# A change to a kernel

A Trainium2 kernel in Tile. Each change is traced through the code before it is run; then its result is given, and at the end why.

## The inputs

From the reference program:

~~~python
D_MODEL = 1024
BATCH = 1
SEQ = 1024
DEPTH = 1
CHUNK = 128
GM_GROUPS = 8
GM_WIDTH = 512
GM_GROUP_DIM = GM_WIDTH // GM_GROUPS
N_HEADS = 8
N_KV_HEADS = 2
HEAD_DIM = 64
Q_PER_KV = N_HEADS // N_KV_HEADS
Q_WIDTH = N_HEADS * HEAD_DIM
KV_WIDTH = N_KV_HEADS * HEAD_DIM
WINDOW = 128
BLOCK = 128
N_BRANCH = 2
D_FF = ((-(-8 * D_MODEL // 3) + 255) // 256) * 256
IN_WIDTH = 2 * GM_WIDTH + Q_WIDTH + 2 * KV_WIDTH + N_BRANCH * D_MODEL
N_MOD = 6
EPS = 1e-6
NEG_INF = -1e30
kernel_name = "hybrid_gmlp_swa_alibi_adaln_encoder"
_drawn_inputs = setup_inputs
def setup_inputs(seed: int = 0) -> dict:
    key = jax.random.key(seed)
    ks = jax.random.split(key, 20)
    f32 = jnp.float32
    def nrm(k, shape, scale):
        return jax.random.normal(k, shape, f32) * scale
    def gain(k, shape):
        return 1.0 + 0.02 * jax.random.normal(k, shape, f32)
    L, D = DEPTH, D_MODEL
    return {
        "x": nrm(ks[0], (BATCH, SEQ, D), 1.0),
        "c": nrm(ks[1], (BATCH, D), 1.0),
        "w_ada": nrm(ks[2], (L, D, N_MOD * D), 0.5 * D ** -0.5),
        "b_ada": nrm(ks[3], (L, N_MOD * D), 0.02),
        "norm1_g": gain(ks[4], (L, D)),
        "w_in": nrm(ks[5], (L, D, IN_WIDTH), D ** -0.5),
        "gm_v_g": gain(ks[6], (L, GM_WIDTH)),
        "gm_w_s": nrm(ks[7], (L, GM_GROUPS, CHUNK, CHUNK), CHUNK ** -0.5),
        "gm_b_s": gain(ks[8], (L, GM_GROUPS, CHUNK)),
        "q_norm_g": gain(ks[9], (L, HEAD_DIM)),
        "k_norm_g": gain(ks[10], (L, HEAD_DIM)),
        "attn_sink": nrm(ks[11], (L, N_HEADS), 0.5),
        "w_a": nrm(ks[12], (L, GM_WIDTH, D), GM_WIDTH ** -0.5),
        "w_b": nrm(ks[13], (L, Q_WIDTH, D), Q_WIDTH ** -0.5),
        "w_o": nrm(ks[14], (L, D, D), D ** -0.5),
        "norm2_g": gain(ks[15], (L, D)),
        "w_ffn_in": nrm(ks[16], (L, D, 2 * D_FF), D ** -0.5),
        "w_ffn_out": nrm(ks[17], (L, D_FF, D), D_FF ** -0.5),
    }
def setup_inputs(seed=0):
    import zlib
    import numpy as np
    out = dict(_drawn_inputs(seed))
    spreads = {}
    factors = {'b_ada': 2.792,
     'norm1_g': 8.0,
     'gm_v_g': 8.0,
     'gm_b_s': 8.0,
     'q_norm_g': 8.0,
     'k_norm_g': 8.0,
     'attn_sink': 8.0,
     'norm2_g': 8.0}
    for name, (base, spread) in spreads.items():
        noise = np.random.default_rng([zlib.crc32(name.encode()), seed]).standard_normal(out[name].shape)
        drawn = base * np.exp(spread * noise) if base else spread * noise
        out[name] = __import__('jax').numpy.asarray(drawn.astype(out[name].dtype))
    for name, factor in factors.items():
        out[name] = (out[name] * factor).astype(out[name].dtype)
    return out
~~~

## The kernel

This version passes the check below. Parts that the changes do not touch are left out, as marked.

~~~python
from contextlib import ExitStack
import concourse.bass as bass
import concourse.tile as tile
from concourse import mybir
from concourse.masks import make_identity
from concourse._compat import with_exitstack
F32 = mybir.dt.float32
F32R = mybir.dt.float32r
BF16 = mybir.dt.bfloat16
AF = mybir.ActivationFunctionType
ALU = mybir.AluOpType
AX = mybir.AxisListType
PSUM = bass.MemoryType.PSUM
P = 128
D = 1024
S = 1024
KT = D // P
HALF = 512
NT = HALF // P
# ... lines 20 to 22 left out
HD = 64
NH = 8
# ... lines 25 to 28 left out
EPS = 1e-6
# ... lines 30 to 56 left out
):
# ... lines 58 to 70 left out
    V, A, G, T = (Engine(e) for e in (nc.vector, nc.scalar, nc.gpsimd, nc.tensor))
# ... lines 72 to 76 left out
    t2 = ctx.enter_context(pool("t2", 4))
# ... lines 78 to 83 left out
    def nm(s):
        n_names[0] += 1
        return f"{s}_{n_names[0]}"
    def mm_bank():
        return psum.tile([P, 512], F32, tag="mm", name=nm("mm"))
    def at_bank():
        return psum.tile([P, 512], F32, tag="at", name=nm("at"))
    def tmp(dt=F32):
        return t2.tile([P, 512], dt, tag="t2", name=nm("t2"))
    def stream(tag):
        return t2.tile([P, 512], F32, tag=tag, name=nm(tag), bufs=2)
    def midt(dt, shape):
        return mid.tile([P, 2048], dt, tag="mid", name=nm("mid")).rearrange(
            "p (a b) -> p a b", a=shape
        )
# ... lines 99 to 107 left out
    def sm(n, name):
        return small.tile([P, n], F32, tag=name, name=nm(name))
    def load(dst, src):
        tc.keep_in_program_order(nc.sync.dma_start(dst, src))
    def store(dst, src):
        return nc.gpsimd.dma_start(dst, src)
    def after(ins, prev):
        if prev is not None:
            tc.add_manual_dep(
                ins.ins, prev.ins.name,
                mybir.DependencyInfo(mybir.DependencyClass.NoSync, mybir.DependencyReason.DATA),
                reason="issue order")
        return ins
# ... lines 121 to 144 left out
    V.tensor_scalar(zeros, ones, 0.0, None, op0=ALU.mult)
    nhalf = const.tile([P, 16], F32, tag="nhalf", name="nhalf")
    V.memset(nhalf, -0.5)
    epsc = const.tile([P, 1], F32, tag="epsc", name="epsc")
    V.memset(epsc, EPS)
# ... lines 150 to 175 left out
    def ada_pair(k):
        r = midt(F32, 2)
# ... lines 178 to 192 left out
    x0d, x1sd, pd = rows_d(KT, "x0d"), rows_d(KT, "x1sd"), rows_d(KT, "pd", 2048)
# ... lines 194 to 197 left out
    attp = apool_ctx.enter_context(pool("attp", 6))
    silu_c = cpool.tile([P, D], F32, tag="c", name="silu_c")
    rows = apool.tile([P, GW + 2 * HD + NH], F32, tag="rows", name="rows")
    vgain, gq, gk = rows[:, :GW], rows[:, GW : GW + HD], rows[:, GW + HD : GW + 2 * HD]
    sinkb = rows[:, GW + 2 * HD :]
    gqk = apool.tile([P, HD], F32, tag="gqk", name="gqk")
    nsink = apool.tile([P, NH], F32, tag="nsink", name="nsink")
    bias = apool.tile([P, NH, 384], BF16, tag="bias", name="bias")
    def attention_constants():
        tc.keep_in_program_order(V.scalar_tensor_tensor(
            out=gqk, in0=gq, scalar=HD ** -0.5, in1=gk, op0=ALU.mult, op1=ALU.mult))
        V.tensor_scalar(nsink, sinkb, -1.0, None, op0=ALU.mult)
    def bias_base():
        d0, d1 = tmp()[:, :384], tmp()[:, :384]
        G.iota(d0, pattern=[[1, 384]], base=-P, channel_multiplier=-1,
               allow_small_or_imprecise_dtypes=True)
        V.tensor_scalar(d1, d0, -1.0, None, op0=ALU.mult)
        V.tensor_tensor(d0, d0, d1, op=ALU.max)
        V.tensor_scalar(d1, d0, float(P), NEG, op0=ALU.is_gt, op1=ALU.mult)
        return d0, d1
    def build_bias(d0, d1, heads, prev=None):
        for h in heads:
            after(V.scalar_tensor_tensor(
# ... lines 221 to 224 left out
    def open_bank(bank, one, zero):
        T.matmul(bank, zero, one.unsqueeze(1).to_broadcast([P, 4, P]), start=True, stop=False)
    def rstd(sums, n, r):
        ms = sm(5, "ms")
        V.tensor_scalar(ms[:, :n], sums, 1.0 / D, EPS, op0=ALU.mult, op1=ALU.add)
        return G.tensor_tensor(r[:, :n], ms[:, :n], nhalf[:, :n], op=ALU.pow)
    def col_rstd(ss, n, r):
        pt = at_bank()
        for i in range(n):
            T.matmul(pt[:, i : i + 1], ss[:, i * P : (i + 1) * P], ones[:, 0:1], start=True, stop=True)
        rstd(pt[:, :n], n, r)
    def spread(r, n, bc=None):
        bc = at_bank() if bc is None else bc
# ... lines 238 to 241 left out
    def ss_tile():
        return small.tile([P, 640], F32, tag="ss", name=nm("ss"), bufs=1)
    rcol = [const.tile([P, 5], F32, tag=f"rcol{i}", name=f"rcol{i}") for i in range(4)]
    def sumsq(src, first, ss, q=None):
        if first:
            A.activation(ss, src, AF.Square)
        else:
            q = tmp() if q is None else q
            A.activation(q, src, AF.Square)
# ... lines 251 to 253 left out
        V.scalar_tensor_tensor(out=dst, in0=src, scalar=mod[:, sc + k : sc + k + 1], in1=rb,
                               op0=ALU.mult, op1=ALU.mult)
        A.activation(hH, dst, AF.Identity, bias=shift)
        V.scalar_tensor_tensor(out=hL, in0=dst, scalar=shift, in1=hH.bitcast(F32),
                               op0=ALU.add, op1=ALU.subtract)
    def split(src, dh, dl, eng=None):
        A.copy(dh, src)
        (eng or V).tensor_tensor(dl, src, dh.bitcast(F32), op=ALU.subtract)
    def kv_norms(banks, n):
        ms = sm(10, "kms")
        i = 0
        for bk, w in banks:
            m = w // 256
            kk = tmp()[:, : 2 * P].rearrange("p (t c) -> p t c", c=P)
            A.activation(kk[:, :m, :], bk[:, :w].rearrange("p (t c) -> p t c", c=256)[:, :, :P],
                         AF.Square)
            V.tensor_reduce(out=ms[:, 2 * i : 2 * (i + m)],
                            in_=kk[:, :m, :].rearrange("p t (h d) -> p (t h) d", d=HD),
                            axis=AX.X, op=ALU.add)
            i += m
        V.tensor_scalar(ms[:, : 2 * n], ms[:, : 2 * n], 1.0 / HD, EPS, op0=ALU.mult, op1=ALU.add)
        r = sm(10, "krs")
        G.tensor_tensor(r[:, : 2 * n], ms[:, : 2 * n], nhalf[:, : 2 * n], op=ALU.pow)
        return r
    def v_tile(ps):
        vt = attp.tile([P, 2, P], F32R, tag="vt", name=nm("vt"), bufs=5)
        for h in range(NKV):
            split(ps[:, h * HD : (h + 1) * HD], vt[:, h, h * HD : (h + 1) * HD],
                  vt[:, h, (1 - h) * HD : (2 - h) * HD])
        return vt
    def k_scale(ps, r, kd):
        for h in range(NKV):
            V.scalar_tensor_tensor(
                out=kd[:, h, 0, :], in0=ps[:, h * HD : (h + 1) * HD], scalar=r[:, h : h + 1],
# ... lines 288 to 290 left out
    def k_transpose(i, kds):
        n = len(kds)
        pt = at_bank()
        for h in range(NKV):
            for a, kd in enumerate(kds):
                o = (h * n + a) * P
                T.transpose(pt[:, o : o + P], kd[:, h].rearrange("p a b -> p (a b)"), ident)
        src = pt[:, : NKV * n * P].rearrange("p (h t) -> p h t", h=NKV)
        cols = slice(i * P, (i + n) * P)
        A.copy(kbuf[:, 0, :, cols], src)
        V.tensor_tensor(kbuf[:, 1, :, cols], src, kbuf[:, 0, :, cols].bitcast(F32), op=ALU.subtract)
    def q_norm(q):
        qq = tmp()
        A.activation(qq, q, AF.Square)
        ms = sm(NH, "qms")
        V.tensor_reduce(out=ms, in_=qq.rearrange("p (h d) -> p h d", d=HD), axis=AX.X, op=ALU.add)
        V.tensor_scalar(ms, ms, 1.0 / HD, EPS, op0=ALU.mult, op1=ALU.add)
        r = sm(NH, "qrs")
        G.tensor_tensor(r, ms, nhalf[:, :NH], op=ALU.pow)
        return r
    def q_mult(q, r):
        q3 = q.rearrange("p (h d) -> p h d", d=HD)
        V.tensor_tensor(q3, q3, r.unsqueeze(2).to_broadcast([P, NH, HD]), op=ALU.mult)
    def q_split(q):
        q3 = q.rearrange("p (h d) -> p h d", d=HD)
        out = []
        for g in range(2):
            qg = q3[:, g * 4 : g * 4 + 4, :]
            qhl = attp.tile([P, 512], F32R, tag="pt", name=nm("qhl"), bufs=6)
            q4 = qhl.rearrange("p (h a d) -> p h a d", a=2, d=HD)
            split(qg, q4[:, :, 0, :], q4[:, :, 1, :])
            out.append(qhl)
        return out
    def q_transpose(qhls, qdst, bank=at_bank):
        for g, qhl in enumerate(qhls):
            pt = bank()
            for j in range(4):
                T.transpose(pt[:, j * P : (j + 1) * P].bitcast(F32R),
                            qhl[:, j * P : (j + 1) * P], identr)
            A.copy(qdst[:, g * 4 : g * 4 + 4, :], pt.rearrange("p (h t) -> p h t", t=P))
# ... lines 331 to 335 left out
    def scores(b, koff, kv, qs):
# ... lines 337 to 339 left out
        nmx = sm(QPK, "nmx")
        lbs = []
        for j in range(QPK):
            h = kv * QPK + j
            ps = at_bank()
            T.matmul(ps[:, :n], qs[:, h, :], kbuf[:, 0, kv, kc], start=True, stop=False)
            T.matmul(ps[:, :n], qs[:, h, :], kbuf[:, 1, kv, kc], start=False, stop=True)
            lb = attp.tile([P, 384], F32, tag="lb", name=nm("lb"), bufs=8)[:, :n]
# ... lines 348 to 352 left out
        return lbs, nmx, sm(QPK, "es")
    def exps(lbs, nmx, es, kv):
        V.tensor_tensor(es, sinkb[:, kv * QPK : (kv + 1) * QPK], nmx, op=ALU.add)
        den = sm(QPK, "den")
        for j in range(QPK):
            act[0] = after(A.activation(lbs[j], lbs[j], AF.Exp, bias=nmx[:, j : j + 1], scale=-1.0,
                                        accum_out=den[:, j : j + 1]), act[0])
        act[0] = after(A.activation(es, es, AF.Exp), act[0])
        return den
    def normalise(lbs, es, den):
        V.tensor_tensor(den, den, es, op=ALU.add)
# ... lines 364 to 366 left out
    def transposed(lbs):
        pts = []
        for c in range(0, lbs[0].shape[-1], P):
            pt = at_bank()
            for j in range(QPK):
                T.transpose(pt[:, j * P : (j + 1) * P], lbs[j][:, c : c + P], ident)
            pH = attp.tile([P, 512], F32R, tag="pt", name=nm("pH"), bufs=6)
            pL = attp.tile([P, 512], F32R, tag="pt", name=nm("pL"), bufs=6)
            split(pt, pH, pL)
            pts.append((pH, pL))
        return pts
    def values(b, koff, kv, pts, vts, i, oH, oL):
        lo = window(b, koff)[0]
        po = at_bank()
        for sb, pt in enumerate(pts):
            vt = vts[lo + sb]
            for e in range(2):
                T.matmul(po, vt[:, kv, :], pt[e], start=sb + e == 0,
                         stop=sb == len(pts) - 1 and e == 1)
        rows = slice(kv * HD, (kv + 1) * HD)
        rest = slice((1 - kv) * HD, (2 - kv) * HD)
        o = stream("xs")[rows, :]
        A.copy(o, po[rest, :])
        V.tensor_tensor(o, po[rows, :], o, op=ALU.add)
        cols = slice(i * P, (i + 1) * P)
        split(o.rearrange("p (j t) -> p j t", t=P), oH[rows, :, cols], oL[rows, :, cols], G)
    EARLY = 6
    Q = HALF
    firsts, raw2 = {}, []
    def first_unit(i):
        r = raw_unit(w_gate[EARLY - 2 + i])
        h, l = (firsts[p][:, i * UNIT : (i + 1) * UNIT] for p in range(2))
        A.copy(h, r)
        V.tensor_tensor(l, r, h.bitcast(F32), op=ALU.subtract)
# ... lines 401 to 415 left out
    def ada_load():
        if ada_queue:
            col, gain = ada_queue.pop(0)
            ada_ahead.append((col, gain, raw_unit(w_ada2[col - GT1])))
    def ada_next(more=True):
        if not ada_ahead:
            return
        col, gain, r = ada_ahead.pop(0)
# ... lines 424 to 428 left out
    def ada_half_load(tag="hs"):
        if ada_queue:
            col, gain = ada_queue.pop(0)
# ... lines 432 to 435 left out
    def ada_pair_load():
        i = ada_queue[0][0] - GT1
        t = midt(F32, 2)
        store(t, w_ada2[i : i + 2].rearrange("a p b -> p a b"))
        for j in range(2):
            col, gain = ada_queue.pop(0)
            ada_ahead.append((col, gain, t[:, j, :]))
    def ada_half(more=None, prev=None):
        if not ada_halves:
            return
        col, gain, t = ada_halves.pop(0)
        part = sm(16, "part")[:, :1]
        for i, acc_col in enumerate((acc_mod[:, col : col + 1], part)):
            after(V.scalar_tensor_tensor(out=t[i], in0=t[i], scalar=1.0,
                                         in1=silu_c[:, i * 512 : (i + 1) * 512], op0=ALU.mult,
                                         op1=ALU.mult, accum_out=acc_col), prev)
        added(acc_mod[:, col : col + 1], part)
# ... lines 453 to 460 left out
        V.tensor_tensor(dst, dst, src, op=ALU.add)
    next_x = {}
    def x_square(i):
        if i == 0:
            next_x["ms"] = sm(8, "xms")
# ... lines 466 to 468 left out
        A.activation(xk, xk, AF.Square, accum_out=next_x["ms"][:, i : i + 1])
    def x_rstd():
        m = next_x["ms"].rearrange("p (t c) -> p t c", c=2)
        s = sm(4, "xs4")
# ... lines 473 to 478 left out
    def block_load(k, name):
        if k < 4:
            if name == "b1":
                chunk[name] = stream("xs")
                after(G.tensor_tensor(chunk[name], *(x[:, k, :].bitcast(F32) for x in blk["B22"]),
# ... lines 484 to 486 left out
            store(chunk[name], (x0d if name[0] == "a" else x1sd)[4 * int(name[1]) + k])
    def block_part(name, k, src, kind, bias=None):
# ... lines 489 to 491 left out
        if bias is None:
            A.copy(h, src)
            return lambda: V.tensor_tensor(l, src, h.bitcast(F32), op=ALU.subtract)
        A.activation(h, src, AF.Identity, bias=bias)
        return lambda: V.scalar_tensor_tensor(out=l, in0=src, scalar=bias, in1=h.bitcast(F32),
                                              op0=ALU.add, op1=ALU.subtract)
    def block_sums(k, part, kinds, cast=None, last_low=None):
# ... lines 499 to 535 left out
        V.tensor_tensor(a1, b1, a1, op=ALU.subtract)
# ... lines 537 to 544 left out
    raws, gunits, acc, held = {}, {}, {}, []
# ... lines 546 to 578 left out
    GSTEP = ((0, 0, "B11", 0), (1, 0, "T3", 1), (0, 1, "B21", 0), (2, 0, "T2", 2),
             (1, 1, "T4", 1), (3, 0, "T1", 2), (2, 1, "B22", 2))
    def gate_step(d, i):
        u, part, name, b = GSTEP[i]
# ... lines 583 to 585 left out
        w, t, bank = gunits[d][u], blk[name], acc[d, b]
# ... lines 587 to 592 left out
    def gate_evict(d, i):
        bank, g, c = acc[d, GSTEP[i][3]], gate_t.get(d), base_t.get(d)
# ... lines 595 to 609 left out
    def gating(d, hf=None, out=None):
        g, b = gate_t[d], branch_t[d]
        cs = slice(0, 4) if hf is None else slice(2 * hf, 2 * hf + 2)
        V.scalar_tensor_tensor(out=g[:, cs, :], in0=g[:, cs, :], scalar=1.0, in1=b[:, cs, :],
                               op0=ALU.add, op1=ALU.mult)
# ... lines 615 to 619 left out
    def half(hf):
        base = hf * NT
        koff = 0 if hf == 0 else NT - 1
        if hf == 0:
            in_order[0] = True
            xts = [midt(F32, 4) for _ in range(2)]
            xt = [xts[k // 4][:, k % 4, :] for k in range(KT)]
# ... lines 627 to 636 left out
            wq0, wu0 = (wpool.tile([P, UNIT], F32, tag="raw", name=nm("raw")) for _ in range(2))
            load(wq0[:, :512], w_q[0][:, :512])
            load(wu0[:, :512], w_u[0][:, :512])
            qps = [mm_bank() for _ in range(NT)]
            total = at_bank()
            def still(banks, first=False):
                for bank in banks:
                    T.matmul(bank, zeros, zeros.unsqueeze(1).to_broadcast([P, 4, P]),
                             start=first, stop=False)
            still([total] + qps[:1], True)
            turned = at_bank()
# ... lines 648 to 650 left out
            A.activation(sm(QPK, "es"), ones[:, :QPK], AF.Sqrt)
# ... lines 652 to 654 left out
            still(qps[1:], True)
            cond = [at_bank() for _ in range(2)]
# ... lines 657 to 659 left out
            def square(k, n):
                A.activation(sqs[k // 4][:, k % 4 : (n - 1) % 4 + 1, :],
                             xts[k // 4][:, k % 4 : (n - 1) % 4 + 1, :], AF.Square)
# ... lines 663 to 668 left out
            for q in range(4):
# ... lines 670 to 672 left out
                still(qps[: (1, 1, 0, 0)[q]])
                if q < 2:
                    V.tensor_copy(silu_c[:, q * 512 : (q + 1) * 512], cond[q])
            root = sm(5, "ms")[:, :NT]
            A.activation(root, total.rearrange("p (t c) -> p t c", c=P)[:, :, 0], AF.Sqrt,
                         scale=1.0 / D, bias=epsc)
            bc = at_bank()
            still(qps[:3])
# ... lines 681 to 685 left out
            pair = lambda: [wpool.tile([P, UNIT], F32R, tag=x, name=nm(x)) for x in ("wh", "wl")]
            wq, wu = pair(), pair()
            first_half, second_half = slice(0, 512), slice(512, UNIT)
            def high(w, raw, part):
                A.copy(w[0][:, part], raw[:, part])
            def lower(w, raw, part):
                V.tensor_tensor(w[1][:, part], raw[:, part], w[0][:, part].bitcast(F32),
                                op=ALU.subtract)
            def scaled(k, rb, part=slice(0, HALF)):
                V.scalar_tensor_tensor(out=xt[k][:, part], in0=xt[k][:, part],
                                       scalar=mod[:, SC1 + k : SC1 + k + 1],
                                       in1=rb[:, part], op0=ALU.mult, op1=ALU.mult)
# ... lines 698 to 703 left out
            for part in (slice(0, 256), slice(256, HALF)):
                scaled(0, bc, part)
                A.activation(hH[0][:, 0, part], xt[0][:, part], AF.Identity, bias=mod[:, SH1 : SH1 + 1])
            high(wu, wu0, first_half)
            A.copy(rb, bc)
# ... lines 709 to 712 left out
            still(qps[:3])
# ... lines 714 to 719 left out
        def halo_rows():
            raw, sq = xhb[:, 0, :], xhb[:, 1, :]
            ms = next_x["ms"] = sm(8, "xms")
            V.memset(ms[:, 1:2], 0.0)
            A.activation(sq, raw, AF.Square, accum_out=ms[:, 0:1])
            return rstd(ms[:, 0:1], 1, rcol[0][:, NT:])
        halo_banks, row_low = {}, {}
        halo_banks = {}
        def halo_turned(g):
            pt = halo_banks[g] = at_bank()
            for i in range(4):
                T.transpose(pt[:, i * P : (i + 1) * P], xhb[:, 0, (4 * g + i) * P : (4 * g + i + 1) * P],
                            ident)
        def halo_columns(g):
            pt = halo_banks[g]
            full = xhb[:, 1, g * 512 : (g + 1) * 512]
            for i in range(4):
                k = 4 * g + i
                A.activation(full[:, i * P : (i + 1) * P], pt[:, i * P : (i + 1) * P], AF.Identity,
                             scale=mod[:, SC1 + k : SC1 + k + 1], bias=mod[:, SH1 + k : SH1 + k + 1])
            hi, lo = (hl4[:, j + 4 * g : j + 4 * g + 4, :].rearrange("p k t -> p (k t)") for j in (0, KT))
            A.copy(hi, full)
            V.tensor_tensor(lo, full, hi.bitcast(F32), op=ALU.subtract)
        def kv_tile(t):
            bank = kv_banks[t] = at_bank()
            for k in range(KT):
                w = kvs[k // 4]
                o = slice(k % 4 * 256, k % 4 * 256 + 256)
                hi, lo = chunks(k)[t] if t < NT else (hl4[:, k, :], hl4[:, KT + k, :])
                mm3(bank[:, :256], (hi, lo), (w[0][:, o], w[1][:, o]), k == 0, k == KT - 1)
        kv_banks, kvs = {}, []
        def project_first(ubk):
# ... lines 752 to 754 left out
            root_row = None
            for k in range(KT):
                x, (j, odd) = xt[k], divmod(k, 2)
# ... lines 758 to 762 left out
                if k:
                    end_shift(k)
                    A.activation(h, x, AF.Identity, bias=sh)
                    if not odd:
                        wu_ = pair()
                        A.copy(wu_[0], wu_raw)
# ... lines 769 to 774 left out
                elif not odd and k < KT - 2:
                    wq_next = raw_unit(w_q[j + 1])
                elif k >= KT - 2:
# ... lines 778 to 785 left out
                elif not odd:
# ... lines 787 to 796 left out
                else:
                    lower(wu_, wu_raw, second_half)
                    if k < KT - 1:
                        wq_after = pair()
                        A.copy(wq_after[0], wq_next)
                        lower(wq_after, wq_next, first_half)
                if k == 4:
                    root_row = halo_rows()
# ... lines 805 to 816 stand in the diff
                    lower(kvs[1], kv_raws[1], slice(0, UNIT))
                    build_bias(*base_bias, (6, 7))
                o = slice(odd * 512, odd * 512 + 512)
                sts = chunks(k)
                def product(banks, w, a, b):
                    for t in range(NT):
                        first = banks is ubk and k + a + b == 0
                        T.matmul(banks[t], sts[t][a], w[b][:, o], start=first,
                                 stop=k == KT - 1 and (a, b) == ((0, 1) if banks is ubk else (1, 0)))
                q_group = [(qps, wq_, 0, 0), (qps, wq_, 0, 1), (qps, wq_, 1, 0)]
# ... lines 827 to 829 left out
                elif k < KT - 1:
                    group = q_group + u_group
                else:
                    group = u_group + q_group
                for n, args in enumerate(group):
                    product(*args)
                    if k == KT - 1 and n == 2:
                        for t in range(NT):
# ... lines 838 to 843 stand in the diff
            project_first([at_bank() for _ in range(NT)])
        else:
            qps = [mm_bank() for _ in range(NT)]
            kbk = [at_bank() for _ in range(3)]
            kps = [kbk[t][:, :256] for t in range(nkv)]
            for k in range(KT):
                if k == 0:
                    wq, wk = early.pop(0), early.pop(0)
# ... lines 852 to 861 left out
                q_parts = [(qps[t], sts[t], wq, oq, 512) for t in range(NT)]
                k_parts = [(kps[t], st, wk, ok, 256) for t, st in enumerate(sts[1:])]
# ... lines 864 to 873 left out
                elif k > 3:
# ... lines 875 to 879 left out
        if hf == 0:
            attention_constants()
        else:
            G.tensor_copy(kbuf[:, :, :, 0 : 2 * P], kbuf[:, :, :, 3 * P : 5 * P].bitcast(F32))
            vts[0], vts[1] = halo_v[3], halo_v[4]
        qs = [midt(F32R, 16), midt(F32R, 16)]
        q_of = lambda t: qs[t // 2][:, (t % 2) * 8 : (t % 2) * 8 + 8, :]
# ... lines 887 to 893 stand in the diff
            o = (k % 2) * 512
            for t in range(NT):
                cols = slice(t * P, (t + 1) * P)
                mm3(vps[t], (hH[k // 4][:, k % 4, cols], hL[k // 4][:, k % 4, cols]),
                     (wv[0][:, o : o + 512], wv[1][:, o : o + 512]), k == 0, k == KT - 1)
        srcs = [w_u[k] for k in range(4)] if hf else [w_v[k] for k in range(1, 4)]
        ng = len(srcs)
        srcs += [w_gb[0], w_ga[0], w_gb[1], w_ga[1], w_s]
        srcs += [w_ab[0], w_ab[1]]
        units = []
# ... lines 904 to 906 left out
        def prepare(eng=G):
            if srcs:
                units.append(unit(srcs.pop(0), eng))
                low_of[0] = unit_low[0]
        def begin_unit():
            r = raw_unit(srcs.pop(0))
            h, l = (wpool.tile([P, UNIT], F32R, tag=x, name=nm(x)) for x in ("wh", "wl"))
            A.copy(h, r)
            units.append((h, l))
            return lambda: V.tensor_tensor(l, r, h.bitcast(F32), op=ALU.subtract)
        def prepare_due():
            for _ in range(due[0]):
                prepare()
            due[0] = 0
# ... lines 921 to 925 left out
        def gate(wg):
            pg = mm_bank()
            gate_part(wg, pg, range(KT))
            return pg
        def u_filler(k, ts):
            wu = units[k // 2]
            if not ups:
                ups.extend(mm_bank() for _ in range(NT))
            o = (k % 2) * 512
            for t in ts:
                cols = slice(t * P, (t + 1) * P)
                mm3(ups[t], (hH[k // 4][:, k % 4, cols], hL[k // 4][:, k % 4, cols]),
                     (wu[0][:, o : o + 512], wu[1][:, o : o + 512]), k == 0, k == KT - 1)
            if k == KT - 1:
                for t in ts:
                    A.copy(ut[:, t, :], ups[t])
# ... lines 942 to 948 stand in the diff
                mm3(vps[t], (hH[k // 4][:, k % 4, cols], hL[k // 4][:, k % 4, cols]),
                    (wv[0][:, o : o + 512], wv[1][:, o : o + 512]), False, k == KT - 1)
            if k == KT - 1:
                for t in ts:
                    vgs.append(tmp())
                    A.copy(vgs[t], vps[t])
            if k % 2 and ts[-1] == NT - 1:
                due[0] += 1
        def gate_filler(i, ks):
            if ks[0] == 0:
                gates0.append(mm_bank())
            gate_part(units[ng + i], gates0[i], ks)
# ... lines 961 to 967 stand in the diff
                if fillers:
                    f = fillers.pop(0)
                    f[0](*f[1:])
        if hf == 0:
            def x_spread():
                bc = spread(rcol[1], NT)
                next_x["rb"] = ss_tile()[:, :HALF]
                A.copy(next_x["rb"], bc)
# ... lines 976 to 979 left out
            def x_mod(k):
                if k == 0:
                    t = [hid() for _ in range(4)]
                    h_next.extend((t[::2], t[1::2]))
                if k + 2 < KT:
                    x_load(k + 2)
                if k < KT:
# ... lines 987 to 989 left out
                    store(x1sd[k], xk)
                    after(A.activation(h_next[0][k // 4][:, k % 4, :], xk, AF.Identity,
# ... lines 992 to 995 left out
            def x_low(k):
                hi, lo = (t[k // 4][:, k % 4, :] for t in h_next)
                V.scalar_tensor_tensor(out=lo, in0=xks.pop(k),
                                       scalar=mod[:, SH1 + k : SH1 + k + 1],
                                       in1=hi.bitcast(F32), op0=ALU.add, op1=ALU.subtract)
        kdt = mid.tile([P, 2048], F32, tag="mid", name=nm("kd")).rearrange(
            "p (t h a d) -> p t h a d", h=NKV, a=2, d=HD)
        turn_k = lambda t, n: k_transpose(t + 2 * hf, [kdt[:, i] for i in range(t, t + n)])
        def q_step(s):
            i, kv = work[s]
            return scores(base + i, koff, kv, qs[i // 2][:, (i % 2) * 8 : (i % 2) * 8 + 8, :])
        work = [(i, kv) for i in range(NT) for kv in range(NKV)]
        nw = len(work)
        if hf == 0:
            kr, raw_of, qr = {}, {}, []
            kraw = lambda t: raw_of[t // 2][:, t % 2 * 256 : t % 2 * 256 + 256]
            def k_evict(t):
                if t % 2 == 0:
                    raw_of[t // 2] = attp.tile([P, 512], F32, tag="pt", name=nm("kraw"), bufs=6)
                (V.tensor_copy if t % 2 else A.copy)(kraw(t), kv_banks.pop(t)[:, :256])
            def k_norm(*ts):
# ... lines 1017 to 1098 stand in the diff
        else:
            kraw, banks = [], []
            for b in range(3):
                r = attp.tile([P, 512], F32, tag="pt", name=nm("kraw"), bufs=6)
                (V.tensor_copy if b % 2 else A.copy)(r[:, :256], kbk[b][:, :256])
                banks.append((r, 256))
                kraw.append(r[:, :256])
            vps = [mm_bank() for _ in range(NT)]
            wvs.append(unit(w_v[1], V))
            kr = kv_norms(banks, nkv)
            v_product(0)
            qr = [q_norm(qraw[:, t, :]) for t in range(2)]
            for t in range(nkv):
                vts[t + 2 * hf] = v_tile(kraw[t][:, P : 2 * P])
            v_product(1)
            wvs.append(unit(w_v[2], V))
            qr += [q_norm(qraw[:, t, :]) for t in range(2, NT)]
            scale_k = lambda ts: [k_scale(kraw[t], kr[:, 2 * t : 2 * t + 2], kdt[:, t]) for t in ts]
            scale_k((0, 1))
            v_product(2)
            q_mult(qraw[:, 0, :], qr[0])
            v_product(3)
            q0 = q_split(qraw[:, 0, :])
            turn_k(0, 2)
            scale_k(range(2, nkv))
            wvs.append(unit(w_v[3], V))
            q_mult(qraw[:, 1, :], qr[1])
            v_product(4)
            vH = midt(F32R, GROUPS)
            vL = midt(F32R, GROUPS)
            ut = midt(F32, NT)
            oH = midt(F32R, 4)
            oL = midt(F32R, 4)
            gH = midt(F32R, 4)
            gL = midt(F32R, 4)
            for t in range(NT):
                if t == NT - 1:
                    den = exps(*sc, work[0][1])
                    end_unit = begin_unit()
                q_transpose(q0, q_of(t))
                if t < NT - 1:
                    q0 = q_split(qraw[:, t + 1, :])
                    if t < NT - 2:
                        q_mult(qraw[:, t + 2, :], qr[t + 2])
                    if t == NT - 2:
                        A.activation(sm(QPK, "es"), ones[:, :QPK], AF.Exp)
                        sc = q_step(0)
                    v_product(5 + t)
                if t == 0:
                    for i in range(2, nkv, 2):
                        turn_k(i, min(2, nkv - i))
                if t < 2:
                    prepare(V)
            vgs = [tmp() for _ in range(NT)]
            vr = sm(NT, "vr")
            for t in range(NT):
                V.tensor_copy(vgs[t], vps[t])
        pts = None
        for s in range(nw):
            if s:
                prepare_due()
                sc = q_step(s)
# ... lines 1161 to 1168 stand in the diff
                x_rstd()
            if hf == 0 and s == 5:
                load(silu_d, silu_c)
            normalise(sc[0], sc[2], den)
            if s == 0:
                end_unit()
            st = sc[0]
            if s == nw - 1:
                for vg in vgs:
                    act[0] = after(A.activation(vg, vg, AF.Gelu_apprx_tanh), act[0])
                for t, vg in enumerate(vgs[:3]):
# ... lines 1180 to 1182 left out
            if s:
                i, kv = work[s - 1]
                values(base + i, koff, kv, pts, vts, i, oH, oL)
            if s == nw - 1:
                A.activation(stream("hs"), vgs[3], AF.Square, accum_out=vr[:, 3:])
                for vg in vgs[:2]:
                    V.tensor_tensor(vg, vg, vgain, op=ALU.mult)
                V.tensor_scalar(vr, vr, 1.0 / GW, EPS, op0=ALU.mult, op1=ALU.add)
# ... lines 1191 to 1196 stand in the diff
            V.tensor_tensor(vg, vg, vgain, op=ALU.mult)
        for t, vg in enumerate(vgs):
            cs = slice(t * HD, (t + 1) * HD)
            v3 = vg.rearrange("p (g d) -> p g d", d=HD)
            A.activation(vH[:, :, cs], v3, AF.Identity, scale=vr[:, t : t + 1])
            V.scalar_tensor_tensor(
                out=vL[:, :, cs], in0=v3, scalar=vr[:, t : t + 1], in1=vH[:, :, cs].bitcast(F32),
                op0=ALU.mult, op1=ALU.subtract)
        end_unit()
        for t in range(NT):
            act[0] = after(A.activation(ut[:, t, :], ut[:, t, :], AF.Gelu_apprx_tanh), act[0])
        i, kv = work[-1]
        values(base + i, koff, kv, pts, vts, i, oH, oL)
        fill(99)
        prepare()
        ws = units[ng + 4]
        for gp in range(GROUPS // 2):
            pg = at_bank()
# ... lines 1215 to 1220 left out
            for e in range(2):
                g = 2 * gp + e
                uu = ut[:, :, g * HD : (g + 1) * HD]
                V.scalar_tensor_tensor(
                    out=uu, in0=pg[:, e * 256 : (e + 1) * 256].rearrange("p (n d) -> p n d", d=HD),
# ... lines 1226 to 1228 left out
        def gate_act(pg):
            sg = tmp()
# ... lines 1231 to 1233 left out
        prepare()
        for ct in range(4):
            pt = at_bank()
            for t in range(NT):
                T.transpose(pt[:, t * P : (t + 1) * P], ut[:, t, ct * P : (ct + 1) * P], ident)
            split(pt, gH[:, ct, :], gL[:, ct, :])
        gates = sgs
        wab = units[ng + 5 : ng + 7]
# ... lines 1242 to 1246 left out
        if hf == 0:
# ... lines 1248 to 1251 left out
            jobs.extend((k, lambda k=k: x_mod(k)) for k in range(KT))
            jobs.append((7, lambda: x_mod(KT)))
        else:
            apool_ctx.close()
            jpools.append(ffn_ctx.enter_context(pool("j", 6, reuse_waits="tile")))
            kinds[:] = (lambda: midt(F32R, 4)), (lambda: jt(F32R, 4)), hid
# ... lines 1258 to 1260 left out
            jobs.extend((2 * k + p, lambda k=k, p=p: block_sums(
                k, p, kinds, (lambda: gate_prep_b(2)) if k == 3 else None))
                        for k in range(4) for p in range(2) if k + p < 4)
        for d in range(KT):
            in_order[0] = d < 2 or hf == 1 and d > 5
            if 1 - hf <= d < KT - 1 - hf:
                wab.append(unit(None, V, abr.pop(0)))
# ... lines 1268 to 1272 left out
            if hf and d == 5:
                gate_load(2, store)
# ... lines 1275 to 1277 left out
            ms = []
            for br, t in ((1, (oH, oL)), (0, (gH, gL))):
# ... lines 1280 to 1282 left out
                pb = mm_bank()
# ... lines 1284 to 1287 left out
                if d < 2:
                    sg = gates.pop(0)
                    V.scalar_tensor_tensor(out=sg, in0=sg, scalar=1.0, in1=pb, op0=ALU.add,
                                           op1=ALU.mult)
                    ms.append(sg)
                else:
                    c = tmp()
                    copies[d] = A.copy(c, pb)
                    j = 2 * hf + br
                    nc.scalar.dma_start(pd[d][:, j * Q : (j + 1) * Q], c)
            if d < 2:
                V.tensor_tensor(ms[0], ms[0], ms[1], op=ALU.add)
                store(md[hf][d], ms[0])
            in_order[0] = hf == 1 and (d < 1 or d > 5)
            while jobs and jobs[0][0] <= d:
                jobs.pop(0)[1]()
# ... lines 1304 to 1312 left out
    def held_projection():
        w, t = held.pop()
        pb = at_bank()
# ... lines 1316 to 1318 left out
        c = tmp()
        A.copy(c, pb)
# ... lines 1321 to 1325 left out
    def m_load(m, hf, k, t=None):
        m_src[k] = t = stream("hs") if t is None else t
        store(t, md[hf][k])
    def m_split(m, k):
        h, l = (x[:, k % 4, :] for x in m[k // 4])
        split(m_src.pop(k), h, l)
# ... lines 1332 to 1423 left out
    for hf in range(2):
# ... lines 1425 to 1495 left out
        V.tensor_tensor(l, src, h.bitcast(F32), op=ALU.subtract)
# ... lines 1497 to 1540 left out
    STEPS = ((0, 0, "B11", "a", True), (0, 1, "B21", "b", True), (1, 0, "T2", "a", False),
# ... lines 1542 to 1545 left out
    def product(f, i):
        u, part, t, b, first = STEPS[i]
# ... lines 1548 to 1636 left out
        V.tensor_tensor(out, a, b, op=ALU.add)
# ... lines 1638 to 1643 left out
        V.scalar_tensor_tensor(out=x[:, k, :], in0=x[:, k, :], scalar=mod[:, SC2 + col : SC2 + col + 1],
                               in1=rb, op0=ALU.mult, op1=ALU.mult)
# ... lines 1646 to 1651 left out
        V.scalar_tensor_tensor(out=X0[:, k, :], in0=X1[:, k, :], scalar=SHA(k + 4),
                               in1=X0[:, k, :], op0=ALU.add, op1=ALU.add)
# ... lines 1654 to 1656 left out
        V.scalar_tensor_tensor(out=m, in0=X0[:, k, :], scalar=SHA(k + 4 * q), in1=m,
                               op0=ALU.subtract, op1=ALU.subtract)
# ... lines 1659 to 1661 left out
        V.scalar_tensor_tensor(out=t[1][:, k, :], in0=X1[:, k, :], scalar=SHA(k + 4),
                               in1=t[0][:, k, :].bitcast(F32), op0=ALU.add, op1=ALU.subtract)
# ... lines 1664 to 1709 left out
    def prepare(to, n=99):
        while n and done[0] < min(len(parts), 2 * to + 2):
            (f, u), p = parts[done[0]]
            prep(f, u, p)
            done[0] += 1
            n -= 1
# ... lines 1716 to 1755 left out
    with tc.manual_schedule():
# ... lines 1757 to 1902 left out
        def gain_dots(n):
            for g, (at, to) in enumerate(AT):
                if n == at:
                    row_load(g)
                if n in (to, to + 1):
                    j, col = n - to, GT2 + g
                    part = sm(16, "part")[:, :1]
# ... lines 1910 to 1918 left out
        def step_mm(n, d, half=slice(0, Q)):
# ... lines 1920 to 1922 left out
            ds, ts = slice(d * P, (d + 1) * P), slice(Q + half.start, Q + half.stop)
# ... lines 1924 to 1959 left out
def _layout(inputs):
# ... lines 1961 to 1969 left out
    xt = x.T
# ... lines 1971 to 2017 left out
~~~

## The check

Each version is built for the chip and then run in the instruction-level simulator with its race detector on. The run must end, and the outputs must be finite and agree with the reference within bounds. A version can fail by a data race, a semaphore race, a deadlock, NaN or inf, wrong values, a read of memory that it has not written, or a refusal by the build. The simulator fills memory that was never written with NaN and refuses most reads of bytes that still belong to an earlier tile. Tile gives a tile its slot at its first write; tiles of one tag take their slots in the order in which the code first writes them, while other ready work may be reordered; a deadlock over slots is found when the kernel is built. The race detector takes semaphore waits and drains, with what follows from them, as order. Queue order serves between TensorE's matmuls and transposes, except in the row-tile case below; on another engine it does not order a compute instruction's write after an earlier compute instruction's read, whatever the distance. It also counts as data races, when nothing orders them, two engines on one PSUM bank and 32-partition quadrant, reads included; two matmuls from different row tiles of one tiling mode into one bank and quadrant; and two Pool instructions in which different Q7 cores both read or both write the same 16 partitions, the cores being counted from each operand's start partition. A wait on an engine's compute instruction covers its earlier compute instructions. Most reads of SBUF or PSUM bytes last written under another tensor's name are refused, padding included.

## Change 1, to the kernel above

~~~diff
--- before.py
+++ after.py
@@ -805,12 +805,8 @@
                 if k == 5:
                     load(rows, rowv.partition_broadcast(P))
                     A.activation(xhb[:, 0, :], xhb[:, 0, :], AF.Identity, scale=rcol[0][:, NT:])
-                if k > 5:
-                    for i in range(4) if k == 6 else range(4, KT):
-                        root_row = after(store(x0d[i], xt[i]), root_row)
-                if k == KT - 2:
+                if k == KT - 1:
                     kvs.append(unit(None, V, kv_raws[0]))
-                if k == KT - 1:
                     w = midt(F32R, 2)
                     kvs.append([w[:, e, :] for e in range(2)])
                     high(kvs[1], kv_raws[1], slice(0, UNIT))
@@ -838,6 +834,8 @@
                             A.copy(ut[:, t, :], ubk[t])
                 if odd and k < KT - 1:
                     wq_, wq_raw, wu_raw = wq_after, wq_next, wu_next
+            for i in range(KT):
+                root_row = after(store(x0d[i], xt[i]), root_row)
         kv_raws = []
         if hf == 0:
             ut = midt(F32, NT)
@@ -887,7 +885,7 @@
         wvs = [] if hf == 0 else [unit(w_v[0], V)]
         in_order[0] = True
         qraw = midt(F32, 4)
-        for t in range(NT):
+        for t in range(NT if hf else 0):
             (V.tensor_copy if t % 2 else A.copy)(qraw[:, t, :], qps[t])
         def v_product(k):
             wv = wvs[k // 2]
@@ -942,7 +940,7 @@
             if k % 2 and ts[-1] == NT - 1:
                 due[0] += 1
         def v_filler(k, ts):
-            wv = units[(k - 2) // 2]
+            wv = units[k // 2 - 1] if k > 1 else wvs[0]
             o = (k % 2) * 512
             for t in ts:
                 cols = slice(t * P, (t + 1) * P)
@@ -961,7 +959,7 @@
             if ks[-1] == KT - 1 and i < 2:
                 due[0] += 1
         fillers = [(u_filler if hf else v_filler, k, (t, t + 1))
-                   for k in range(0 if hf else 2, KT) for t in (0, 2)]
+                   for k in range(0 if hf else 1, KT) for t in (0, 2)]
         fillers += [(gate_filler, i, (k, k + 1)) for i in range(4) for k in range(0, KT, 2)]
         def fill(n):
             for _ in range(n):
@@ -1017,82 +1015,89 @@
                 r = kv_norms([(raw_of[ts[0] // 2], 256 * len(ts))], len(ts))
                 for n, t in enumerate(ts):
                     kr[t] = r[:, 2 * n : 2 * n + 2]
-            def q_norms(*ts):
-                ms, r = sm(16, "part"), sm(16, "part")
-                for n, t in enumerate(ts):
-                    qq = tmp()
-                    A.activation(qq, qraw[:, t, :], AF.Square)
-                    V.tensor_reduce(out=ms[:, n * NH : (n + 1) * NH],
-                                    in_=qq.rearrange("p (h d) -> p h d", d=HD), axis=AX.X, op=ALU.add)
-                V.tensor_scalar(ms, ms, 1.0 / HD, EPS, op0=ALU.mult, op1=ALU.add)
-                G.tensor_tensor(r, ms, nhalf, op=ALU.pow)
-                qr.extend(r[:, n * NH : (n + 1) * NH] for n in range(len(ts)))
-            def q_ready(t):
+            def q_evict(t):
+                (V.tensor_copy if t % 2 else A.copy)(qraw[:, t, :], qps[t])
+            def q_root(t):
+                qr.append(q_norm(qraw[:, t, :]))
+            def q_scale(t):
                 q_mult(qraw[:, t, :], qr[t])
-                return q_split(qraw[:, t, :])
+            def q_halves(t):
+                q0[t] = q_split(qraw[:, t, :])
+            def q_turn(t, bank=at_bank):
+                q_transpose(q0.pop(t), q_of(t), bank)
             def v_split(t):
                 vts[t] = halo_v[t] = v_tile(kraw(t)[:, P:])
             def k_put(t):
                 k_scale(kraw(t), kr[t], kdt[:, t])
+            q0 = {}
             v_raw = raw_unit(w_v[0])
-            kv_tile(0)
-            q_norms(0, 1)
+            for t in range(3):
+                kv_tile(t)
+            q_evict(0)
+            q_evict(1)
+            q_root(0)
+            q_evict(2)
+            q_evict(3)
+            q_root(1)
             wvs.append(unit(None, V, v_raw))
-            kv_tile(1)
             k_evict(0)
-            q0 = q_ready(0)
+            q_scale(0)
+            q_root(2)
             k_evict(1)
+            q_halves(0)
             k_norm(0, 1)
-            q_norms(2, 3)
-            kv_tile(2)
-            q_transpose(q0, q_of(0), mm_bank)
-            q0 = q_ready(1)
+            q_scale(1)
+            q_root(3)
+            k_put(0)
+            k_put(1)
+            q_halves(1)
+            q_turn(0, mm_bank)
             v_split(0)
             v_split(1)
+            q_scale(2)
+            k_evict(2)
             kv_tile(3)
-            q_transpose(q0, q_of(1), mm_bank)
-            k_put(0)
-            k_put(1)
-            q0 = q_ready(2)
-            prepare(V)
-            k_evict(2)
             turn_k(0, 2)
+            q_turn(1, mm_bank)
             k_evict(3)
-            k_norm(2, 3)
+            halo_turned(0)
             vps = [mm_bank() for _ in range(NT)]
-            v_product(0)
-            halo_turned(0)
             A.activation(sm(QPK, "es"), ones[:, :QPK], AF.Exp)
+            oH = midt(F32R, 4)
+            oL = midt(F32R, 4)
             vH = midt(F32R, GROUPS)
             vL = midt(F32R, GROUPS)
-            oH = midt(F32R, 4)
-            oL = midt(F32R, 4)
             gH = midt(F32R, 4)
             gL = midt(F32R, 4)
             sc = q_step(0)
+            v_product(0)
             halo_columns(0)
-            v_split(2)
-            v_split(3)
-            k_put(2)
-            k_put(3)
-            turn_k(2, 2)
-            q_transpose(q0, q_of(2), at_bank)
-            v_product(1)
             den = exps(*sc, work[0][1])
+            k_norm(2, 3)
+            prepare(V)
+            q_halves(2)
             halo_turned(1)
             halo_columns(1)
-            prepare(V)
-            q0 = q_ready(3)
-            kv_tile(4)
-            q_transpose(q0, q_of(3), at_bank)
-            end_unit = begin_unit()
+            end_unit = lambda: None
             vgs = []
             vr = sm(NT, "vr")
-            def halo_step(s):
-                if s == 1:
+            def beside(s):
+                if s == 0:
+                    k_put(2)
+                    k_put(3)
+                    turn_k(2, 2)
+                    v_split(2)
+                    v_split(3)
+                elif s == 1:
+                    q_turn(2)
+                    q_scale(3)
+                    q_halves(3)
+                    kv_tile(4)
+                elif s == 2:
                     k_evict(4)
                     k_norm(4)
-                elif s == 2:
+                    q_turn(3)
+                elif s == 3:
                     v_split(4)
                     k_put(4)
                     turn_k(4, 1)
@@ -1161,8 +1166,8 @@
                 pts = transposed(st)
                 den = exps(*sc, work[s][1])
             fill(FA - (hf == 0 and s < 2))
-            if hf == 0 and s in (1, 2):
-                halo_step(s)
+            if hf == 0:
+                beside(s)
             if hf == 0 and 0 < s < 7:
                 x_square(s + 1)
             if hf == 0 and s == 7:
@@ -1191,6 +1196,8 @@
                 G.tensor_tensor(vr, vr, nhalf[:, :NT], op=ALU.pow)
             fill(FB)
         pts = transposed(st)
+        if hf == 0:
+            prepare_due()
         fill(FC)
         end_unit = begin_unit()
         for vg in vgs[2:]:
~~~

### Trace

**1. The diff, hunk by hunk.**
- `store(x0d[i], xt[i])` moves from k = 6 and 7 to after the loop of `project_first`. It touches the two `mid` tiles of `xts`, DRAM x0d and the `root_row` chain.
- `kvs.append(unit(None, V, kv_raws[0]))` moves from k = 6 to k = 7, with tags wh and wl.
- The eviction of `qps` to `qraw` moves for hf 0 into `q_evict`.
- `v_filler` indexes `wvs[0]` for k < 2 and `units[k // 2 - 1]` above. The fillers now start at k = 1.
- The hf 0 preamble is reordered over tags at, mm, pt, vt and mid. `v_product(1)`, one `prepare(V)` and one `begin_unit` go. `halo_step` (s = 1, 2) becomes `beside` (s = 0 to 3).
- `beside(s)` is called after `fill(FA ...)` in each step.
- `prepare_due()` is added after the last `transposed(st)`.

**2. The stores.** Does x0d still receive the same bytes? `scaled` writes `xt[k]` by k = 7, and no printed line after that writes them, so the value is the same. Could `w = midt(F32R, 2)` at k = 7 wait for an `xts` slot whose readers now come later in the code? The stores use `nc.gpsimd` directly and hang only on `xt` and `root_row`, neither of which depends on `w`. They are ready work that may go first. The count of `mid` slots is left out.

**3. `kvs[0]` at k = 7.** Its first reader is `kv_tile(0)`, after `project_first`, and `kvs.append` for index 0 still precedes the append for index 1. This closes.

**4. `qraw`.** `q_evict(0)` and `q_evict(1)` precede `q_root(0)`, and `q_evict(2)` and `q_evict(3)` precede `q_root(1)`. `q_scale(t)` always follows `q_root(t)`: `qr` is appended in the order 0, 1, 2, 3, and `q_scale(0)` comes after the first append. `q_scale(2)` is before `q_halves(2)`, and `q_scale(3)` is before `q_halves(3)`. This closes.

**5. PSUM banks.** `kv_tile(0..2)` hold three at banks. `k_evict(0)`, `k_evict(1)` and `k_evict(2)` free them before `kv_tile(3)` needs its own beyond a fourth. `q_turn(0, mm_bank)` and `q_turn(1, mm_bank)` take two mm banks each, after all four `qps` are evicted, and `vps` follows. `halo_turned(0)` holds one at bank across `q_step(0)`, where each score bank is read by its own step. These waits resolve forwards.

**6. Keys, queries and values.** Block 0 (s = 0, 1) needs key tiles 0 and 1, turned by `turn_k(0, 2)`. Block 1 (s = 2, 3) needs tile 2, turned in `beside(0)`. Block 2 (s = 4) needs query tile 2, turned in `beside(1)`. Block 3 (s = 6) needs key tile 4 and query tile 3, from `beside(3)` and `beside(2)`. `values` for block 1 runs at s = 3 with `vts[2]` from `beside(0)`. `kv_tile(4)` reads `hl4`, which both `halo_columns` calls wrote before the loop. No read of unwritten bytes arises here.

**7. The v product.** `v_product(0)` opens the banks with start. The fillers run k = 1 with `wvs[0]`, k = 2, 3 with `units[0]`, k = 4, 5 with `units[1]` and k = 6, 7 with `units[2]`. Each k from 1 to 7 is added once. `prepare(V)` makes `units[0]`. The finished k = 1 adds one to `due`, and the next `prepare_due()` makes `units[1]`. k = 3 brings `units[2]`. FA and FB are left out, so the exact margin cannot be counted.

**8. Tag pt, before the loop.** Every allocation says `bufs=6`. `k_evict(0)` takes 1 (raw0). `q_halves(0)` and `q_halves(1)` take 2 each, for 5 in all. `k_evict(2)` takes the sixth (raw1). `q_turn(0)`, `q_turn(1)`, `v_split(0)`, `v_split(1)` and `k_put` free all but raw1. `q_halves(2)` brings the count to 3. `beside(0)` reads raw1 for the last time, leaving 2.

**9. Tag pt, s = 1 and 2.** At s = 1 `transposed(st)` on block 0 has two chunks: 4 tiles plus the 2 of `q_halves(2)` make 6. `q_turn(2)` frees 2 and `q_halves(3)` takes 2. `values` frees 4. At s = 2 `transposed` takes 4 again, for 6 live. Then `k_evict(4)` needs a seventh for raw2 before `q_turn(3)` is written. Is that a cycle? The transposes of `q_turn(3)` run on TensorE and read only `qhl` and `identr`. They need two at banks beside the one of `kv_tile(4)`, and no ACT result of `k_evict(4)`. They can free two slots while ACT waits. With order kept per engine this closes.

**10. Tag pt, s = 3.** raw2 is alive: `k_norm(4)` read it at s = 2, but its last readers, `v_split(4)` and `k_put(4)`, stand in `beside(3)`. The step begins with `pts = transposed(st)`. `st` is the `sc[0]` of s = 2, and work[2] = (1, 0), an inner block. Its window is tiles 0, 1 and 2, 384 columns, as `lb` and `bias` are sized, so `range(0, 384, P)` gives three chunks and 6 tiles. The earlier pts are freed by `values` at s = 2, and `qhl` by `q_turn(3)`. Demand is 6 + 1 = 7 on 6 slots.

raw2, pH0, pL0, pH1, pL1 and pH2 fill the six. pL2 is first written by the VectorE subtract in `split(pt, pH, pL)`, which must wait for a release. Its own five companions are released only by `values(...)` at the end of s = 3, whose last matmul reads pL2. raw2 is released only after the VectorE subtracts of `v_split(4)` and the VectorE `k_scale` of `k_put(4)`. Both come later in the code on the same engine.

**11. May VectorE pass them forward?** `in_order[0] = True` stands just before `qraw`, and no printed line clears it before the loop over d. The `Engine` wrapper that reads it is left out, but its name and the toggles by d point to program order per engine. With that order, pL2's subtract waits for raw2, and raw2 waits for subtracts queued behind it: a cycle. If VectorE work could be reordered, `v_split(4)` and `k_put(4)` would be ready and the cycle would open.

**12. Against the older placement.** There `k_evict(4)` ran at s = 1 and raw2 was last read at s = 2, beside a block 0 `transposed` of 4 tiles: 5 live. At s = 3 raw2 was gone and 6 tiles fitted exactly. The constant of 6 agrees with the older order and not with the later one.

**13. Remaining places.** Tag vt holds five tiles for five calls. `end_unit = lambda: None` is called at s = 0 harmlessly, and `begin_unit()` rebinds it after the loop. `prepare_due()` at the end only drains what is due. oH and oL are declared earlier, but the slot comes at first write.

**14. Weighing.** The one fault found is the seventh pt tile at s = 3. It would be found at build time as a deadlock over slots, before any value is computed. It rests on VectorE being held in program order, which the unseen wrapper decides. Everything else traced closes or depends on uncounted `mid`, wh and wl slots, whose failure would be of the same kind, or on the fill margin that step 7 could not count. The forecast is a deadlock.

Verdict before the run: it deadlocks (chance of passing: 20 in 100).

### Result

The version deadlocked.

~~~text
DeadlockException: Deadlock detected!
Tile hs_278_1485 (needed by I-1486, InstDMACopy from kernel.py::111) is waiting for a slot of tag 'hs' of pool 't2' (bufs=2); all of that tag's slots are held by hs_224_1280, hs_250_1381.
Tile pL_220_1245 (needed by I-1247, InstTensorTensor from kernel.py::66) is waiting for a slot of tag 'pt' of pool 'attp' (bufs=6); all of that tag's slots are held by kraw_190_1147, pH_213_1226, pH_216_1235, pH_219_1244, pL_214_1227, pL_217_1236.
If the tiles on a line above must be live at the same time, raise bufs= for their tag or give some of them another tag.
  line 2020, in kernel: with _tile.TileContext(nc) as tc:
~~~

## Trying a fix

Step 10 found it, and step 11's in-order reading fits the run. The `pt` line is its seventh tile: pL_220 (I-1247) is pL2, kraw_190 is raw2, and the pH/pL holders are its five companions. The `hs` line is likely work queued behind the stall.

~~~diff
--- before.py
+++ after.py
@@ -1095,10 +1095,10 @@
                     kv_tile(4)
                 elif s == 2:
+                    q_turn(3)
                     k_evict(4)
                     k_norm(4)
-                    q_turn(3)
-                elif s == 3:
                     v_split(4)
                     k_put(4)
+                elif s == 3:
                     turn_k(4, 1)
         else:
~~~

At s = 2 `q_turn(3)` first frees two of six slots, so four pts and raw2 make five. `v_split(4)` and `k_put(4)` then end raw2 before s = 3, whose three chunks take exactly six. The fifth `vt` tile moves earlier but still has its own slot. The main risk is a hidden slot or fill-count fault after s = 3, since the `hs`, `wh` and `wl` sequences rest partly on left-out lines. A pass is more likely than not. Chance of passing: 70 in 100.

The patched version passed the check.

The pass confirms that ending raw2 within s = 2 removes the deadlock; the patched version was not run on a chip. The patch cures the fault for the check and keeps the rest of the change. It gives up the later place of `v_split(4)` and `k_put(4)`. Putting `q_turn(3)` before `k_evict(4)` was not tested alone, and step 9 argues that the earlier order closes too. The reading of the `hs` line rests on left-out lines.

## Why change 1 failed

The deciding rule is in the check's text and the message: a tile of a tag with no free slot waits for the release of an earlier one, and a ring of such waits is a deadlock found at build time. One link of the ring is not in the trace. Only the last matmul of `values(...)` reads pL2. The earlier ones are written after the transposes of `turn_k(4, 1)`, which read what `k_put(4)` writes, so on a TensorE kept in order they likely wait for `k_put(4)` too. Before the change, raw2 was last read at s = 2, beside a block 0 window of two chunks.

On a chip. The build stops while the instructions are being ordered, so no program exists and nothing reaches a chip.

The trace in hindsight. The forecast of a deadlock was right, and steps 10 and 11 decided it. Step 10 left a link out: pL2 holds back only the last matmul of `values(...)`. Step 9's count of 4 + 2 = 6 live tiles at s = 2 before raw2 holds, and raw2 did get its slot, as that step argued. Step 11 rested on the unprinted `Engine` wrapper; the result supports its reading of program order. Step 7 left FA and FB uncounted, and step 2 the `mid` slots; the patched version passed with both as the change had them. The trace did not foresee the `hs` line. The patched version leaves every line that allocates an `hs` tile as it was and passes, which fits a consequence of the same stall.

To carry over. When a reordering delays the last reader of a tile past the next step's allocations of the same tag, count the live tiles at that later step with its largest window, here three chunks instead of two, and check whether the releasing reads stand behind the waiting write on an engine kept in order.
